# A change to a kernel

A Trainium2 kernel in raw Bass. Each change is traced through the code before it is run; then its result is given, and at the end why.

## The inputs

From the reference program:

~~~python
D_MODEL = 1024
BATCH = 1
SEQ = 256
DEPTH = 1
GRID_W = 64
CTX_LEN = 256
N_MIXERS = 2
A_HEADS = 4
A_DK = 128
A_DV = 256
N_DIR = 2
CHUNK = 64
D_FF = 2816
EPS = 1e-6
A_PROJ = 2 * A_HEADS * A_DK + A_HEADS * A_DV + D_MODEL + 2 * N_DIR * A_HEADS
N_A = sum(1 for i in range(DEPTH) if i % N_MIXERS == 0)
N_B = DEPTH - N_A
DEPTH_2 = 2
N_A_LAYERS = DEPTH_2 // 2
N_B_LAYERS = DEPTH_2 - N_A_LAYERS
N_SUBLAYERS = 3
GLA_HEADS = 4
GLA_DK = D_MODEL // 2 // GLA_HEADS
GLA_DV = D_MODEL // GLA_HEADS
GLA_GATE_RANK = 16
GLA_TAU = 16.0
GLA_CHUNK = 64
MLA_HEADS = 8
QK_NOPE = 128
QK_ROPE = 64
V_HEAD = 128
KV_LORA = 256
Q_LORA = 384
ROPE_THETA = 10000.0
Q_BLOCK = 128
MAX_POS_OFFSET = 1024
_drawn_inputs = setup_inputs
def setup_inputs(seed=0):
    out = dict(first_inputs(seed))
    for name, value in second_inputs(seed + 1).items():
        if name != "x":
            out[name + "_2"] = value
    return out
def setup_inputs(seed=0):
    import zlib
    import numpy as np
    out = dict(_drawn_inputs(seed))
    spreads = {}
    factors = {'g_ffn': 3.145,
     'a_head_gain': 5.197,
     'f_b_conv': 8.0,
     'kv_cond_b_2': 8.0,
     'mla_g_q_2': 3.983}
    for name, (base, spread) in spreads.items():
        noise = np.random.default_rng([zlib.crc32(name.encode()), seed]).standard_normal(out[name].shape)
        drawn = base * np.exp(spread * noise) if base else spread * noise
        out[name] = __import__('jax').numpy.asarray(drawn.astype(out[name].dtype))
    for name, factor in factors.items():
        out[name] = (out[name] * factor).astype(out[name].dtype)
    return out
~~~

## The kernel

This version passes the check below. Parts that the changes do not touch are left out, as marked.

~~~python
import concourse.bass as bass
from concourse import mybir
from contextlib import ExitStack
import numpy as np
D, SEQ, FF = 1024, 256, 2816
P = 128
DT = D // P
FT = FF // P
HEADS, DK, DV, CHUNK = 4, 128, 256, 64
MLA_HEADS, ROPE, Q_LORA = 8, 64, 384
EPS = 1e-6
TILES = 16
# ... lines 13 to 26 left out
FIRST_MODS = 16
# ... lines 28 to 54 left out
def build(nc, w_stream, m_stream, w_gup, xT, ctxT, c_cols, c_row, c2_row, cols_d, const_d,
# ... lines 56 to 58 left out
    LN_EXP = "natural_log_exp_and_others"
    ctx = ExitStack()
    with ctx:
        def sb(name, shape, dt=f32):
            return ctx.enter_context(nc.sbuf_tensor(name, shape, dt))
        sems = {}
        def sem(name):
            if name not in sems:
                sems[name] = ctx.enter_context(nc.semaphore(name))
            return sems[name]
# ... lines 69 to 75 left out
        hhi, hlo = hh[:, :, 0], hh[:, :, 1]
        con = sb("con", [P, N_CONST])
        cb = sb("cb", [P, D])
        T = sb("T", [P, 4, SEQ])
# ... lines 80 to 83 left out
        rd = sb("rd", [P, 2, SEQ])
        lnt = sb("lnt", [P, SEQ])
        rstd = sb("rstd", [P, 2, SEQ])
        junk = rstd[:].rearrange("p a b -> p (a b)")
# ... lines 88 to 94 stand in the diff
        rr = sb("rr", [P, len(ROW_NORMS)])
        cols = sb("cols", [P, N_COLS])
        mod = sb("mod", [P, N_MOD])
        modc = sb("modc", [P, FIRST_MODS])
        ccol = sb("ccol", [P, DT, 2])
        scol = sb("scol", [P, DT, 2])
        coef = sb("coef", [P, 16, DT])
        eps = sb("eps", [P, 1])
        def at(name, kb, shape, dt=f32):
            return nc.alloc_sbuf_tensor_at(name, shape, dt, offset=base + int(kb * 1024))
# ... lines 105 to 110 left out
        gfin = at("gfin", 0, [P, D])
        GU = at("GU", 0, [P, 2, 2, SEQ])
        XN = at("XN", 4, [P, D])
# ... lines 114 to 126 stand in the diff
        LB = at("LB", 12, [P, HEADS, SEQ])
        EB = at("EB", 16, [P, HEADS, SEQ])
        EN = at("EN", 20, [P, HEADS, SEQ])
        GV = at("GV", 24, [P, 2, D])
        SR = at("SR", 32, [P, DT, SEQ])
        GKU = at("GKU", 40, [P, HEADS, SEQ])
# ... lines 133 to 161 left out
        banks = ctx.enter_context(nc.psum_tensor("bank", [P, 8, 512], f32))
        bank = [banks[:, b] for b in range(8)]
        block = ctx.enter_context(nc.Block())
        def col(name, j=0, n=None):
            a, w = COL[name]
            return cols[:, a + j:a + j + (n or 1)]
# ... lines 168 to 170 left out
        ident, ones = cst("ident"), cst("ones")
# ... lines 172 to 191 left out
        def act_split(act, c):
            if c >= N_CHUNKS:
                return
            act.wait_ge(s_raw[c % RAW_SLOTS], 16 * (c // RAW_SLOTS + 1))
            if c >= HI_SLOTS:
                act.wait_ge(s_pe, c - HI_SLOTS + 1)
            nc.scalar.activation(w_hi(c, 0, CW), raw[:, c % RAW_SLOTS], ACT.Copy).then_inc(s_hi, 1)
        def dve_split(dve, c):
# ... lines 200 to 203 left out
            nc.vector.tensor_tensor(w_lo(c, 0, CW), raw[:, c % RAW_SLOTS], w_hi(c, 0, CW).bitcast(f32),
                                    ALU.subtract).then_inc(s_lo, 1)
        def mm(out, lhsT, rhs, start):
            return nc.tensor.matmul(out, lhsT, rhs, start=start, stop=True, skip_group_check=True)
# ... lines 208 to 227 left out
        s_h = sem("input_tile_split")
        s_hhi = sem("input_tile_rounded")
        def pe_pair(pe, c, bk, hi=hhi, lo=hlo, last=True, wait=None, between=None):
            pe.wait_ge(s_lo, c + 1)
            for m in range(2):
                if m and between:
                    between()
                for k in range(DT):
                    if m == 0 and wait is not None:
                        pe.wait_ge(s_h, wait + k + 1)
                    ins = mm3(bank[bk][:, m * SEQ:(m + 1) * SEQ], c, m * DT + k, hi[:, k], lo[:, k], k == 0)
            if last:
                ins.then_inc(s_pe, 1)
        def pe_first_chunks(pe, u0, parts):
            for k in range(DT):
                pe.wait_ge(s_h, u0 + k + 1)
# ... lines 244 to 259 left out
            return bank[2 * t + h][:]
        def out_ready(stage, t, h):
            i = 2 * t + h
# ... lines 263 to 271 stand in the diff
        TAIL = [(i, n) for i in range(4) for n in range(2)]
        HEAD_TAIL = [(0, 0), (1, 0), (2, 0), (0, 1), (1, 1), (2, 1), (3, 0), (3, 1)]
        def pe_out_last(pe, c0, k0, hi, lo, order=TAIL, first=lambda: None, second=lambda: None, mid=None):
            for i, n in order:
# ... lines 276 to 280 left out
                for g in range(2):
                    if (i, n, g) == (3, 1, 1) and mid is not None:
                        mid()
                    k = k0 + 2 * n + g
                    ins = mm3w(out_bank(t, h), c0 + n, g * D + h * 512, tok(hi, k, t), tok(lo, k, t), False)
                if i == 3:
                    ins.then_inc(s_pe, 1)
# ... lines 288 to 295 stand in the diff
            if table:
                act.preload_act_table_set(LN_EXP)
            for j in range(NORMS[n]):
                if wait is not None:
                    act.wait_ge(*wait(j))
                if n and j == 0:
                    act.wait_ge(s_stat, n)
                nc.scalar.activation(sq(n)[:, j], src(j), ACT.Square).then_inc(s_sq, 1)
        def pe_stat(pe, n):
            before = sum(NORMS[:n])
            if n:
                pe.wait_ge(s_ln, n)
            for j in range(NORMS[n]):
                pe.wait_ge(s_sq, before + j + 1)
                ins = mm(bank[7][:, (n % 2) * SEQ:(n % 2 + 1) * SEQ], ones, sq(n)[:, j], j == 0)
            ins.then_inc(s_stat, 1)
        def act_rstd(act, n, dim):
            act.wait_ge(s_stat, n + 1)
            if n:
                act.wait_ge(s_rstd, n)
            nc.scalar.activation(lnt[:], bank[7][:, (n % 2) * SEQ:(n % 2 + 1) * SEQ], ACT.Ln, bias=eps[:, 0:1],
                                 scale=1.0 / dim).then_inc(s_ln, 1)
            act.wait_ge(s_ln, n + 1)
            nc.scalar.activation(rstd[:, n % 2], lnt[:], ACT.Exp, scale=-0.5).then_inc(s_rstd, 1)
        def rs(n):
            return rstd[:, n % 2]
        s_vstep = sem("vector_step")
        vsteps = [0]
        def link(dve, ins):
            vsteps[0] += 1
            ins.then_inc(s_vstep, 1)
            dve.wait_ge(s_vstep, vsteps[0])
        s_astep = sem("scalar_step")
        asteps = [0]
        def alink(act, ins):
            asteps[0] += 1
            ins.then_inc(s_astep, 1)
            act.wait_ge(s_astep, asteps[0])
# ... lines 334 to 338 left out
        def dve_modulate(dve, n, A, sh, stage, src, hi=hhi, lo=hlo):
            u0 = U[stage]
            dve.wait_ge(s_rstd, n + 1)
            for j in range(DT + 1):
                if j < DT:
                    if u0 or j >= 3:
                        dve.wait_ge(s_h, u0 + max(j - 2, 0))
                    nc.vector.scalar_tensor_tensor(out=T[:, j % 3], in0=src[:, j], scalar=A(j), in1=rs(n),
                                                   op0=ALU.mult, op1=ALU.mult).then_inc(s_t, 1)
                if j:
                    k = j - 1
                    dve.wait_ge(s_hhi, u0 + k + 1)
                    nc.vector.scalar_tensor_tensor(out=lo[:, k], in0=T[:, k % 3], scalar=sh(k),
                                                   in1=hi[:, k].bitcast(f32), op0=ALU.add,
                                                   op1=ALU.subtract).then_inc(s_h, 1)
        def act_modulate(act, sh, stage, hi=hhi):
            t0 = MODULATED[stage]
            for j in range(DT):
                act.wait_ge(s_t, t0 + j + 1)
                nc.scalar.activation(hi[:, j], T[:, j % 3], ACT.Identity, bias=sh(j)).then_inc(s_hhi, 1)
        U, _n = {}, 0
# ... lines 360 to 398 left out
        def pe_pre(pe, pre, t, halves=(0, 1)):
            for half in halves:
                pe.wait_ge(s_xn, 4 * PRES.index(pre) + 2 * t + half + 1)
                for j in range(4 * half, 4 * half + 4):
# ... lines 403 to 406 left out
                    nc.tensor.transpose(turned(t, j), XN[:, j * P:(j + 1) * P], ident).then_inc(s_tpn, 1)
        def pe_turn_out(pe, t):
            for j in range(DT):
                if j % 4 == 0:
                    pe.wait_ge(s_xu, XU["f4"] + 2 * t + j // 4 + 1)
                nc.tensor.transpose(bank[(6, 4)[t] + j // 4][:, (j % 4) * P:(j % 4 + 1) * P],
                                    X[:, t, j * P:(j + 1) * P], ident).then_inc(s_tpn, 1)
# ... lines 414 to 416 left out
        def dve_half(dve, n):
# ... lines 418 to 422 left out
            nc.vector.tensor_scalar(uu[:, n:n + 1], ss[:, n, 0:1], 1.0 / D, EPS, ALU.mult, ALU.add).then_inc(s_uu, 1)
        def act_row_rstd(act, n, src, wait, out=False, between=None):
# ... lines 425 to 440 left out
            nc.scalar.activation(rr[:, n:n + 1], rl[:, n:n + 1], ACT.Exp, scale=-0.5).then_inc(s_rr, 1)
        def act_boundary(act, stage):
            pre = NEXT[stage]
            act.preload_act_table_set(LN_EXP)
            for t in range(2):
# ... lines 446 to 461 left out
                else:
                    act.wait_ge(s_tpn, turned_from(None) + 8 * t + 8)
                    nc.scalar.activation(OUT[:, 4:8, t * P:(t + 1) * P], four(bank[(7, 5)[t]][:]),
                                         ACT.Copy).then_inc(s_fo, 1)
# ... lines 466 to 469 left out
        def act_scaled(act, name, t, tiles):
# ... lines 471 to 473 left out
            for j in tiles:
                act.wait_ge(s_tpn, p0 + bank_turned(t, j))
                ins = nc.scalar.activation(TX[:, j], turned(t, j), ACT.Identity, bias=mod[:, m0 + j:m0 + j + 1],
                                           scale=coef[:, q, j:j + 1])
# ... lines 478 to 603 left out
        def dve_mod_unit(dve, u):
# ... lines 605 to 608 left out
            nc.vector.scalar_tensor_tensor(out=unit_row(u), in0=unit_row(u), scalar=1.0,
                                           in1=(cb if u < COND_UNITS else cb2)[:],
                                           op0=ALU.mult, op1=ALU.mult, accum_out=mod[:, a:a + 1]).then_inc(s_mused, 1)
        def mods(dve, n):
            for _ in range(n):
                dve_mod_unit(dve, units[0])
                units[0] += 1
        def dve_mod_bias(dve, a, b):
            dve.wait_ge(s_mused, b - FIRST_MODS)
            link(dve, nc.vector.tensor_tensor(mod[:, a:b], mod[:, a:b], cols[:, a:b], ALU.add))
# ... lines 619 to 622 left out
        def dve_gate_coef(dve, stage):
            if stage in PLAIN:
                a = 16 if stage == "lstm" else 40
                dve.wait_ge(s_mused, a + 8 - FIRST_MODS)
                nc.vector.tensor_tensor(mod[:, a:a + 8], mod[:, a:a + 8], cols[:, a:a + 8], ALU.add).then_inc(s_cgo, 1)
# ... lines 628 to 631 left out
            nc.vector.scalar_tensor_tensor(out=coef[:, POST_COEF[stage]], in0=mod[:, a:a + DT], scalar=w,
                                           in1=ng(layer, sub, 1), op0=ALU.mult, op1=ALU.mult).then_inc(s_cgo, 1)
        def dve_pre_coef(dve, pre):
            _, at_, q = PRE[pre]
            if pre == "f0":
                g = col("g_ffn", 0, 8)
            elif pre == "kv":
                g = col("kv_g", 0, DT)
            else:
                layer, sub = {"f1": (0, 0), "gla": (0, 1), "f2": (0, 2), "f3": (1, 0), "mla": (1, 1), "f4": (1, 2)}[pre]
                g = ng(layer, sub, 0)
            dve_coef_pre(dve, q, at_, g)
# ... lines 644 to 657 left out
        def pe_ffn(pe, f):
            c0, name = C_FFN[f], f"f{f}"
            pe.wait_ge(s_lo, c0 + 2)
            for t in range(2):
                for k in range(DT):
                    pe.wait_ge(s_h, second_ready(name, k) if t else first_ready(name, k))
# ... lines 664 to 699 left out
            if f == 3:
                pe.wait_ge(s_h, U["kv"] + 4)
# ... lines 702 to 726 left out
        def act_ffn(act, f, rows=lambda t: None, after=()):
# ... lines 728 to 730 left out
            nc.scalar.activation(TW[:, 0], bank[4][:], ACT.Copy).then_inc(s_ub, 1)
# ... lines 732 to 736 left out
            nc.scalar.activation(TW[:, 1], bank[5][:], ACT.Copy).then_inc(s_ub, 1)
# ... lines 738 to 744 left out
            for t in range(FT):
# ... lines 746 to 748 left out
                else:
# ... lines 750 to 753 left out
                    nc.scalar.activation(GU[:, t % 2], banks[:, b:b + 2, SEQ:], ACT.Copy).then_inc(s_part, 1)
                    act_split(act, c0 + t + 3)
                    act.wait_ge(s_add, ADDS * f + t - 1)
                if f == 0:
                    w = conv_columns(t)
                    nc.scalar.activation(CG, gate, ACT.Identity, bias=w[3], scale=w[1]).then_inc(s_cstep, 1)
# ... lines 760 to 763 left out
                nc.scalar.activation(hid_hi[:, t], T[:, t % 3], ACT.Copy).then_inc(s_hidhi, 1)
                rows(t)
            for d in range(FT // 2 - 1):
# ... lines 767 to 769 left out
                if d == 3 and f == 0:
                    act.wait_ge(s_gft, 1)
                    for h in range(2):
                        nc.scalar.activation(gfin[:, h * 512:(h + 1) * 512], bank[6 + h][:], ACT.Copy)\
# ... lines 774 to 780 stand in the diff
            c0, after = C_FFN[f], dict(after)
            def rest(t):
                dve.wait_ge(s_hidhi, FT * f + t + 1)
                nc.vector.tensor_tensor(hid_lo[:, t], T[:, t % 3], hid_hi[:, t].bitcast(f32),
                                        ALU.subtract).then_inc(s_hid, 1)
            for t in range(FT):
# ... lines 787 to 799 left out
                if f == 0:
# ... lines 801 to 804 left out
                    nc.vector.scalar_tensor_tensor(out=CG[:, 64:256], in0=gate[:, 0:192], scalar=w[0], in1=CG[:, 64:256],
                                                   op0=ALU.mult, op1=ALU.add).then_inc(s_cstep, 1)
                    dve.wait_ge(s_cstep, 2 * t + 2)
                    nc.vector.scalar_tensor_tensor(out=CG[:, 0:192], in0=gate[:, 64:256], scalar=w[2], in1=CG[:, 0:192],
                                                   op0=ALU.mult, op1=ALU.add).then_inc(s_conv, 1)
# ... lines 810 to 812 left out
                if t == 0:
                    dve.wait_ge(s_h, U["kv"] + 4 if f == 3 else U[f"f{f}"] + 11)
# ... lines 815 to 818 left out
                nc.vector.tensor_tensor(T[:, t % 3], SG[:, t % 3], value, ALU.mult).then_inc(s_prod, 1)
# ... lines 820 to 834 left out
        s_cb = sem("c_rows_silu")
        s_eps = sem("eps_set")
        s_qk, s_vb = sem("qk_bank_read"), sem("v_bank_read")
# ... lines 838 to 853 stand in the diff
            for k in range(DT):
                pe.wait_ge(s_lo, k + 1)
                for g in range(4):
                    mm(bank[g][:], c4[:, k], w_hi(k, g * 512, (g + 1) * 512), k == 0)
                    ins = mm(bank[g][:], c4[:, k], w_lo(k, g * 512, (g + 1) * 512), False)
# ... lines 859 to 883 left out
            for n, hi, lo in ((1, hhi, hlo), (0, chi, clo)):
                for k in range(DT):
                    if n == 0:
                        pe.wait_ge(s_h, U["ctx"] + k + 1)
# ... lines 888 to 902 left out
            def rows(h):
                if h:
                    pe.wait_ge(s_e, EXPS * h - 1)
                for d in range(2):
                    q = (d * 4 + h) * P
                    ins = mm(bank[2][:, d * SEQ:(d + 1) * SEQ], cst("sel")[0:36, q:q + P], mt[:], True)
                ins.then_inc(s_bc, 1)
            def scores(h):
                if h:
                    pe.wait_ge(s_p, 2 * h)
                for st in range(4):
# ... lines 914 to 955 stand in the diff
            rows(0)
            for st in range(4):
                ins = nc.tensor.transpose(bank[1][:, st * 36:(st + 1) * 36], ut[:, st * P:(st + 1) * P],
                                          ident[0:36, 0:36])
            for t in range(2):
                ins = nc.tensor.transpose(bank[1][:, (4 + t) * 36:(5 + t) * 36], th[:, t * P:(t + 1) * P],
                                          ident[0:36, 0:36])
            ins.then_inc(s_uT, 1)
# ... lines 964 to 1001 stand in the diff
            act.wait_ge(s_in[0], 16)
            nc.scalar.activation(scol[:], ccol[:], ACT.Silu).then_inc(s_scol, 1)
            act.wait_ge(s_scol, 1)
            act.wait_ge(s_eps, 1)
            for n in range(2):
                nc.scalar.activation(c4[:, :, 2 * n:2 * n + 1], scol[:, :, n:n + 1], ACT.Copy).then_inc(s_c4h, 1)
# ... lines 1008 to 1021 left out
            for g in range(4):
                nc.scalar.activation(mrow[:, g * 512:(g + 1) * 512], bank[g][0:4], ACT.Copy).then_inc(s_mrow, 1)
# ... lines 1024 to 1027 left out
            act_rstd(act, N_CTX, D)
            act_modulate(act, lambda j: modc[:, j:j + 1], "ctx", chi)
            act.wait_ge(s_xt, 1)
            for t in range(2):
                nc.scalar.activation(xrow(t, 1), out_bank(t, 1), ACT.Copy).then_inc(s_xc, 1)
# ... lines 1033 to 1039 stand in the diff
                    act_split(act, c + j + 2)
                if j == 6:
                    values_read(0)
                if j == 4:
                    act.wait_ge(s_gr, 1)
                    alink(act, nc.scalar.activation(ga[:], gf[:], ACT.Abs))
                    alink(act, nc.scalar.activation(ga[:], ga[:], ACT.Exp, scale=-1.0))
                    nc.scalar.activation(ga[:], ga[:], ACT.Ln, bias=1.0).then_inc(s_ga, 1)
                if j == 6:
                    act.wait_ge(s_gr, 2)
                    nc.scalar.activation(gb[:], ga[:], ACT.Exp, scale=-1.0).then_inc(s_ga, 1)
            def decay(h, d):
# ... lines 1052 to 1069 stand in the diff
                    nc.scalar.activation(hhi[:, j], T[:, j % 2], ACT.Copy).then_inc(s_hhi, 1)
            act.wait_ge(s_uc, 1)
# ... lines 1072 to 1110 stand in the diff
        def dve_lstm(dve):
            c = C_LSTM
            nc.vector.memset(eps[:], EPS)
            nc.vector.memset(c4[:].bitcast(f32), 0.0).then_inc(s_eps, 1)
# ... lines 1115 to 1137 left out
            for j in range(2):
                dve.wait_ge(s_pe, c + j + 1)
                nc.vector.tensor_copy(flat(Q[:, 2 * j:2 * j + 2]), bank[4 + j][:]).then_inc(s_qk, 1)
            dve_modulate(dve, N_CTX, cq(0), lambda j: modc[:, j:j + 1], "ctx", XC, chi, clo)
            nc.vector.memset(gf[:], 0.0)
            dve.wait_ge(s_xt, 1)
            for t in range(2):
# ... lines 1145 to 1150 stand in the diff
            nc.vector.tensor_copy(gi[0:4], g_all[0:4])
            nc.vector.tensor_copy(two(gi[32:36]), two(g_all[32:36])[:, :, ::-1])
            nc.vector.tensor_copy(gf[0:4], g_all[64:68])
            nc.vector.tensor_copy(two(gf[32:36]), two(g_all[96:100])[:, :, ::-1]).then_inc(s_gr, 1)
            mods(dve, 2)
            for j in range(2):
                dve_split(dve, c + 3 + j + 2)
                dve.wait_ge(s_pe, c + 3 + j + 1)
                for n in range(2):
                    a = 2 + 2 * j + n
# ... lines 1161 to 1167 stand in the diff
            link(dve, nc.vector.tensor_tensor_scan(g_all[0:36], ones[0:36, 0:1].to_broadcast([36, 512]), gf[:], 0.0,
                                                   ALU.mult, ALU.add))
            link(dve, nc.vector.tensor_tensor(gi[:], gi[:], g_all[0:36], ALU.subtract))
            link(dve, nc.vector.tensor_tensor_scan(gf[:], gi[:], gi[:], 0.0, ALU.max, ALU.max))
            nc.vector.tensor_tensor(ga[:], gf[:], g_all[0:36], ALU.add).then_inc(s_gr, 1)
# ... lines 1173 to 1176 left out
            mods(dve, 2)
            dve_split(dve, c + 7)
            mods(dve, 2)
            dve_split(dve, c + 8)
            dve.wait_ge(s_ga, 2)
            nc.vector.tensor_copy(th[0:4], gb[0:4, SEQ:])
# ... lines 1183 to 1192 stand in the diff
            dve.wait_ge(s_uT, 1)
            nc.vector.tensor_copy(flat(uc[:]), bank[1][:, 0:216]).then_inc(s_uc, 1)
            mods(dve, 2)
            dve_split(dve, c + 10)
            dve.wait_ge(s_uc, 1)
            madd = cst("madd").rearrange("p (d s t) -> p d s t", d=2, s=2)
# ... lines 1199 to 1207 stand in the diff
                                                       in1=madd[:, d, st], op0=ALU.add, op1=ALU.add)\
                            .then_inc(s_arg, 1)
            def weighted(h):
                dve.wait_ge(s_s, h + 1)
                for n, d in enumerate((1, 0)):
                    dve.wait_ge(s_e, EXPS * h + 3 * (n + 1))
                    for b in range(2):
# ... lines 1215 to 1243 stand in the diff
                    nc.vector.tensor_tensor(hlo[:, j], T[:, v], hhi[:, j].bitcast(f32), ALU.subtract)\
                        .then_inc(s_h, 1)
            dve.wait_ge(s_in[5], 16)
            exponents(0)
            mods(dve, 2)
            dve_gate_coef(dve, "lstm")
# ... lines 1250 to 1283 stand in the diff
        def act_swiglu(act, f):
            stage = f"f{f}"
            def rows(t):
                if f == 3 and t == 1:
                    act.dma_start(CG.bitcast(i32), pos_d.partition_broadcast(P)).then_inc(s_pos, 16)
            act_ffn(act, f, rows, {7: lambda: act_cos_sin(act)} if f == 3 else ())
            act_boundary(act, stage)
        def bias(dve, stage):
# ... lines 1292 to 1324 left out
        def pe_gla(pe):
            c = C_GLA
            pe.wait_ge(s_lo, c + 2)
            for t in range(2):
                for k in range(DT):
                    pe.wait_ge(s_h, second_ready("gla", k) if t else first_ready("gla", k))
# ... lines 1331 to 1373 left out
            def updates(h):
# ... lines 1375 to 1377 left out
                for n in range(3):
                    half = slice(64 * (n % 2), 64 * (n % 2) + 64)
                    ins = mm(upd(n), kut[h % 2][half, n // 2], GV[half, n // 2, h * DV:(h + 1) * DV], n < 2)
                ins.then_inc(s_upd, 1)
            def output(h):
                pe.wait_ge(s_attr, h + 1)
                pe.wait_ge(s_st, 3 * h + 3)
                if h >= 2:
                    pe.wait_ge(s_y, 2 * HEADS + 2 * h - 2)
# ... lines 1387 to 1395 left out
            def out_chunk(j):
                pe.wait_ge(s_lo, c + 14 + j)
                pe.wait_ge(s_h, U["gla_y"] + 2 * j + 2)
                if j < 2:
                    pe_out_chunk(pe, c + 13 + j, 2 * j, hhi, hlo, j == 0)
# ... lines 1401 to 1426 left out
            pe.wait_ge(s_y, 4 * HEADS - 2)
# ... lines 1428 to 1430 left out
        flat = lambda x: x.rearrange("p a b -> p (a b)")
        def act_gla(act):
# ... lines 1433 to 1437 left out
            nc.scalar.activation(GV[:, 0, 0:512], bank[4][:], ACT.Copy).then_inc(s_gvb, 1)
            act_split(act, c + 3)
            act.wait_ge(s_pe, c + 2)
            nc.scalar.activation(GV[:, 1, 0:512], bank[5][:], ACT.Copy).then_inc(s_gvb, 1)
# ... lines 1442 to 1444 left out
            for h in range(HEADS):
                nc.scalar.activation(LA[:, h], bank[4 + h // 2][:, (h % 2) * SEQ:(h % 2 + 1) * SEQ], ACT.Identity,
                                     bias=col("b_gla", h)).then_inc(s_zr, 1)
# ... lines 1448 to 1450 left out
            nc.scalar.activation(LB[:], LB[:], ACT.Ln, bias=1.0).then_inc(s_gln, 1)
# ... lines 1452 to 1498 left out
        def dve_gla(dve):
# ... lines 1500 to 1560 left out
            def finish_head(h):
                dve.wait_ge(s_rstd, N_GHEAD + h + 1)
                dve.wait_ge(s_r, 4)
                dve.wait_ge(s_h, U["gla_y"] + 2 * h)
                for v in range(2):
                    ins = nc.vector.scalar_tensor_tensor(out=T[:, v], in0=gla_bank(h)[:, v * SEQ:(v + 1) * SEQ],
                                                         scalar=col("g_out", v), in1=rs(N_GHEAD + h),
                                                         op0=ALU.mult, op1=ALU.mult)
                link(dve, ins)
                for v in range(2):
                    nc.vector.tensor_tensor(T[:, v], T[:, v], SR[:, 2 * h + v], ALU.mult).then_inc(s_y, 1)
                for v in range(2):
                    j = 2 * h + v
                    dve.wait_ge(s_hhi, U["gla_y"] + j + 1)
                    nc.vector.tensor_tensor(hlo[:, j], T[:, v], hhi[:, j].bitcast(f32), ALU.subtract)\
                        .then_inc(s_h, 1)
# ... lines 1577 to 1611 left out
        def act_latent(act, l0, n, hi=lhi):
# ... lines 1613 to 1615 left out
        def dve_latent(dve, l0, n, norm, g, srcs, hi=lhi, lo=llo):
# ... lines 1617 to 1713 left out
        def dve_kv(dve):
# ... lines 1715 to 1727 left out
            for h in range(4):
                rows = slice(32 * h, 32 * h + 32)
# ... lines 1730 to 1801 left out
        def act_mla(act):
# ... lines 1803 to 1812 left out
            def exponentials(h):
                act.wait_ge(s_mxx, h + 1)
                for qb in range(2):
                    s = SC[:, h % 2, qb * P:qb * P + P * (qb + 1)]
                    ins = nc.scalar.activation(s, s, ACT.Exp, bias=mx[:, h % 2, qb:qb + 1],
                                               accum_out=sm[:, h % 2, qb:qb + 1])
# ... lines 1819 to 1834 left out
        def dve_mla(dve):
# ... lines 1836 to 1854 left out
            def rest_head(h):
                dve.wait_ge(s_hhi, U["mla_y"] + h + 1)
                nc.vector.tensor_tensor(hlo[:, h], mla_out(h), hhi[:, h].bitcast(f32), ALU.subtract).then_inc(s_h, 1)
# ... lines 1858 to 1922 left out
        def _(sp):
            sp.dma_start(ccol[:], c_cols).then_inc(s_in[0], 16)
            unit = [0]
            def rows(n):
                for u in range(unit[0], min(n, N_UNITS)):
                    if unit_ahead(u) is not None:
                        sp.wait_ge(s_mused, unit_ahead(u) + 1)
                    sp.dma_start(unit_row(u), m_stream[u]).then_inc(s_mod[unit_slot(u)], 16)
                    unit[0] = u + 1
# ... lines 1932 to 1987 left out
        at, w = CON[name]
# ... lines 1989 to 1999 left out
    for st in range(2):
# ... lines 2001 to 2009 left out
def kernel(**inputs):
# ... lines 2011 to 2018 left out
    for n, row in enumerate((0, 32, 64, 96)):
# ... lines 2020 to 2048 left out
    rows = np.concatenate([w_mod[:, FIRST_MODS * P:].T, v["cond_w_2"][0].T, v["kv_cond_w_2"].T, v["cond_w_2"][1].T])
# ... lines 2050 to 2076 left out
~~~

## The check

Each version is built for the chip and then run in the instruction-level simulator with its race detector on. The run must end, and the outputs must be finite and agree with the reference within bounds. A version can fail by a data race, a semaphore race, a deadlock, NaN or inf, wrong values, a read of memory that it has not written, or a refusal by the build. The simulator fills memory that was never written with NaN and refuses most reads of bytes that still belong to an earlier tile. The race detector takes semaphore waits and drains, with what follows from them, as order. Queue order serves between TensorE's matmuls and transposes, except in the row-tile case below; on another engine it does not order a compute instruction's write after an earlier compute instruction's read, whatever the distance. It also counts as data races, when nothing orders them, two engines on one PSUM bank and 32-partition quadrant, reads included; two matmuls from different row tiles of one tiling mode into one bank and quadrant; and two Pool instructions in which different Q7 cores both read or both write the same 16 partitions, the cores being counted from each operand's start partition. A wait on an engine's compute instruction covers its earlier compute instructions. Most reads of SBUF or PSUM bytes last written under another tensor's name are refused, padding included.

## Change 1, to the kernel above

~~~diff
--- before.py
+++ after.py
@@ -88,7 +88,8 @@
         arena = sb("arena", [P, 68 * 256])
         base = nc.sbuf_base - 68 * 1024
         uc = sb("uc", [P, 6, 36])
-        den = sb("den", [P, HEADS, 2, 2])
+        den = sb("den", [P, 2 * HEADS, 2])
+        yr = sb("yr", [P, 2 * HEADS, 3])
         ss = sb("ss", [P, len(ROW_NORMS), 2])
         uu = sb("uu", [P, len(ROW_NORMS)])
         rl = sb("rl", [P, len(ROW_NORMS)])
@@ -114,13 +115,14 @@
         khi = at("khi", 52, [P, DT, SEQ], f32r)
         klo = at("klo", 60, [P, DT, SEQ], f32r)
         OUT = at("OUT", 52, [P, DT, SEQ])
+        YA, YB = at("YA", 0, [P, 2, DV]), at("YB", 2, [P, 2, DV])
         chi = at("chi", 8, [P, DT, SEQ], f32r)
         OS = at("OS", 8, [P, DT, SEQ])
         clo = at("clo", 16, [P, DT, SEQ], f32r)
         EF = [at("EF0", 54, [P, 2, 4, SEQ]), at("EF1", 16, [P, 2, 4, SEQ])]
         Q = at("Q", 24, [P, HEADS, SEQ])
         K = at("K", 28, [P, HEADS, 2 * SEQ])
-        V = at("V", 36, [P, 4, D])
+        V = at("V", 36, [P, 4, HEADS, DV + 1])
         GQ = at("GQ", 0, [P, HEADS, SEQ])
         GK = at("GK", 4, [P, HEADS, SEQ])
         LA = at("LA", 8, [P, HEADS, SEQ])
@@ -263,9 +265,11 @@
             return (s_pe, OUT_LAST[stage] + 1) if i == 3 else (s_yb, 3 * STAGES.index(stage) + i + 1)
         def tok(buf, k, t):
             return buf[:, k, t * P:(t + 1) * P]
-        def pe_out_chunk(pe, c, k0, hi, lo, first):
+        def pe_out_chunk(pe, c, k0, hi, lo, first, fourth=None):
             for g in range(2):
                 for t, h in GROUPS:
+                    if fourth is not None and (t, h, g) == (1, 1, 0):
+                        pe.wait_ge(*fourth)
                     ins = mm3w(out_bank(t, h), c, g * D + h * 512, tok(hi, k0 + g, t), tok(lo, k0 + g, t),
                                first and g == 0)
             ins.then_inc(s_pe, 1)
@@ -288,8 +292,8 @@
                 elif n:
                     ins.then_inc(s_yb, 1)
         s_sq, s_stat, s_rstd, s_ln = sem("squares"), sem("mean_square"), sem("rstd"), sem("log_mean_square")
-        NORMS = [8, 8] + [2] * 4 + [2] * 4 + [2] + [3]
-        N_X1, N_CTX, N_LSTM, N_GHEAD, N_KVL, N_QL = 0, 1, 2, 6, 10, 11
+        NORMS = [8, 8] + [2] * 4 + [2] + [3]
+        N_X1, N_CTX, N_GHEAD, N_KVL, N_QL = 0, 1, 2, 6, 7
         def sq(n):
             return SQF if n < N_KVL else SQL
         def act_squares(act, n, src, wait=None, table=True):
@@ -774,7 +778,7 @@
                             .then_inc(s_gfin, 1)
                 if d in after:
                     after[d]()
-        UP_UNITS = [[3, 2, 2, 1, 1] + [1, 0, 1, 1, 0] * 3 + [1, 0], [2, 1] + [1] * 20, [2, 1] + [1] * 20,
+        UP_UNITS = [[2, 1, 1, 0, 1] + [1, 0, 1, 1, 0] * 3 + [1, 0], [2, 1] + [1] * 20, [2, 1] + [1] * 20,
                     [2, 1] + [1] * 20, [0] + [1] * 8 + [0] * 13]
         DOWN_UNITS = [[2, 1, 2, 1, 2, 1, 2, 2, 2, 0, 0]] + [[2, 1, 2, 1, 2, 1, 2, 1, 1, 0, 0]] * 3 + [[0] * 11]
         def dve_ffn(dve, f, after_up=lambda t: None, after=()):
@@ -838,16 +842,18 @@
         s_gr = sem("gates_read")
         s_ga, s_gd = sem("gate_exp_ln"), sem("gate_rows")
         s_uT, s_uc = sem("u_columns"), sem("u_columns_read")
-        s_os, s_ad, s_sg = sem("o_bank_read"), sem("denominators_abs"), sem("o_sigmoid")
-        s_rc, s_rb = sem("denominators_inverted"), sem("inverse_rows_turned")
+        s_os, s_sg = sem("o_bank_read"), sem("o_sigmoid")
         s_s = sem("qk_scores")
         s_arg, s_e = sem("decay_exponents"), sem("decay_weights")
-        s_p, s_den = sem("weighted_scores"), sem("denominators")
-        s_gw2, s_num = sem("normalised_scores"), sem("numerators")
+        s_p, s_num, s_rc = sem("weighted_scores"), sem("head_rows"), sem("denominators_inverted")
+        s_y0, s_y1, s_yr = sem("first_direction_scaled"), sem("directions_added"), sem("head_rows_rstd")
+        s_yn, s_yt = sem("head_rows_normalised"), sem("head_rows_turned")
         s_y = sem("gated_tile")
         EXPS = 6
-        def head_bank(h):
-            return bank[(6, 4)[h % 2]]
+        def row_bank(t, d):
+            return bank[4 + 2 * t + d]
+        def turned_bank(h):
+            return bank[3 if h < HEADS - 1 else 4]
         def pe_lstm(pe):
             c = C_LSTM
             pe.wait_ge(s_c4, 1)
@@ -914,42 +920,34 @@
                     ins = mm(bank[st // 2][:, (st % 2) * SEQ:(st % 2 + 1) * SEQ], K[:, h, st * P:(st + 1) * P],
                              Q[:, h], True)
                 ins.then_inc(s_s, 1)
-            def denominators(h):
+            def head_rows(h, t):
+                if h:
+                    pe.wait_ge(s_y1, 2 * h + t - 1)
                 for n, d in enumerate((1, 0)):
                     pe.wait_ge(s_p, 2 * h + n + 1)
-                    if h and n == 0:
-                        pe.wait_ge(s_ad, h)
+                    keys_of = [st for st in range(4) if st < 2 or (st - 2 >= t if d else st - 2 <= t)]
+                    for st in keys_of:
+                        ins = mm(row_bank(t, d)[:, 0:DV + 1], EF[h % 2][:, d, st, t * P:(t + 1) * P], V[:, st, h],
+                                 st == 0)
+                ins.then_inc(s_num, 1)
+            def turn_head(h):
+                pe.wait_ge(s_yn, 2 * h + 2)
+                if h:
+                    pe.wait_ge(s_y, 2 * h)
+                for v in range(2):
                     for t in range(2):
-                        at = 4 * t + 2 * d
-                        for st in range(4):
-                            ins = mm(bank[3][:, at:at + 2], EF[h % 2][:, d, st, t * P:(t + 1) * P], ones[:, 0:2],
-                                     st == 0)
-                ins.then_inc(s_den, 1)
-            def inverse_rows(h):
-                pe.wait_ge(s_rc, h + 1)
-                if h >= 2:
-                    pe.wait_ge(s_y, 2 * h - 2)
-                for d in range(2):
-                    for t in range(2):
-                        ins = nc.tensor.transpose(head_bank(h)[:, d * SEQ + t * P:d * SEQ + (t + 1) * P],
-                                                  den[:, h, t, d:d + 1].to_broadcast([P, P]), ident)
-                ins.then_inc(s_rb, 1)
-            def numerators(h):
-                pe.wait_ge(s_gw2, h + 1)
-                for v in range(2):
-                    for st in range(4):
-                        ins = mm(head_bank(h)[:, v * SEQ:(v + 1) * SEQ], V[:, st, h * DV + v * P:h * DV + (v + 1) * P],
-                                 EF[h % 2][:, 0, st], st == 0)
-                ins.then_inc(s_num, 1)
+                        ins = nc.tensor.transpose(turned_bank(h)[:, v * SEQ + t * P:v * SEQ + (t + 1) * P],
+                                                  YB[:, t, v * P:(v + 1) * P], ident)
+                ins.then_inc(s_yt, 1)
             def output_gate(j):
                 if j:
                     pe.wait_ge(s_os, j)
-                pe_pair(pe, c + 9 + j, 5)
+                pe_pair(pe, c + 9 + j, 3)
             def out_chunk(j):
                 pe.wait_ge(s_lo, c + 14 + j)
                 pe.wait_ge(s_h, U["lstm_y"] + 2 * j + 2)
                 if j < 2:
-                    pe_out_chunk(pe, c + 13 + j, 2 * j, hhi, hlo, j == 0)
+                    pe_out_chunk(pe, c + 13 + j, 2 * j, hhi, hlo, j == 0, None if j else (s_y, 2 * HEADS - 2))
             pe.wait_ge(s_in[5], 16)
             pe.wait_ge(s_gd, 1)
             pe.wait_ge(s_vb, 4)
@@ -964,38 +962,34 @@
             values(3)
             pe.wait_ge(s_uc, 1)
             scores(0)
-            pe.wait_ge(s_vb, 8)
             output_gate(0)
             rows(1)
             output_gate(1)
-            denominators(0)
             scores(1)
-            inverse_rows(0)
+            pe.wait_ge(s_vb, 8)
+            head_rows(0, 0)
+            head_rows(0, 1)
+            output_gate(2)
             rows(2)
-            output_gate(2)
-            numerators(0)
-            denominators(1)
             scores(2)
-            pe_stat(pe, N_LSTM)
-            inverse_rows(1)
+            head_rows(1, 0)
+            head_rows(1, 1)
+            rows(3)
             output_gate(3)
-            numerators(1)
-            rows(3)
-            denominators(2)
             scores(3)
-            pe_stat(pe, N_LSTM + 1)
-            inverse_rows(2)
-            numerators(2)
-            denominators(3)
-            pe_stat(pe, N_LSTM + 2)
-            inverse_rows(3)
+            head_rows(2, 0)
+            head_rows(2, 1)
+            pe.wait_ge(s_os, 4)
+            turn_head(0)
+            head_rows(3, 0)
+            turn_head(1)
+            head_rows(3, 1)
+            turn_head(2)
             out_chunk(0)
-            numerators(3)
-            pe.wait_ge(s_os, 4)
-            pe.wait_ge(s_y, 2 * HEADS - 2)
+            turn_head(3)
+            out_chunk(1)
+            pe.wait_ge(s_y1, 2 * HEADS)
             pe_gate_row(pe, "lstm", (5, 6))
-            pe_stat(pe, N_LSTM + 3)
-            out_chunk(1)
             pe_out_last(pe, c + 15, 4, hhi, hlo, HEAD_TAIL, lambda: out_chunk(2), lambda: out_chunk(3))
         def act_lstm(act):
             c = C_LSTM
@@ -1033,7 +1027,8 @@
             def values_read(half):
                 act.wait_ge(s_pe, c + 7 + 2 * half)
                 for b in (1, 3):
-                    nc.scalar.activation(V[:, b, half * 512:(half + 1) * 512], bank[b + 4 * half][:], ACT.Copy)\
+                    nc.scalar.activation(V[:, b, 2 * half:2 * half + 2, 0:DV],
+                                         bank[b + 4 * half][:].rearrange("p (h v) -> p h v", h=2), ACT.Copy)\
                         .then_inc(s_vb, 1)
             for j in range(9):
                 if j > 1:
@@ -1052,18 +1047,29 @@
                 e = EF[h % 2]
                 act.wait_ge(s_arg, 4 * h + 4)
                 if h >= 2:
-                    act.wait_ge(*((s_gw2, h - 1) if d else (s_num, h - 1)))
+                    act.wait_ge(s_num, 2 * h - 2)
                 for st in range(2):
                     nc.scalar.activation(e[:, d, st], bank[2][:, d * SEQ:(d + 1) * SEQ], ACT.Exp,
                                          bias=uc[:, st, 32 * d + h:32 * d + h + 1]).then_inc(s_e, 1)
                 nc.scalar.activation(e[:, d, 2:4], e[:, d, 2:4], ACT.Exp).then_inc(s_e, 1)
             def gate_read(j):
-                act_split(act, c + 9 + j + 2)
                 act.wait_ge(s_pe, c + 9 + j + 1)
-                nc.scalar.activation(flat(OS[:, 2 * j:2 * j + 2]), bank[5][:], ACT.Copy).then_inc(s_os, 1)
-            def magnitudes(h):
-                act.wait_ge(s_den, h + 1)
-                nc.scalar.activation(flat(den[:, h]), bank[3][:, 0:8:2], ACT.Abs).then_inc(s_ad, 1)
+                nc.scalar.activation(flat(OS[:, 2 * j:2 * j + 2]), bank[3][:], ACT.Copy).then_inc(s_os, 1)
+            def first_direction(h, t):
+                u = 2 * h + t
+                act.wait_ge(s_rc, u + 1)
+                if h:
+                    act.wait_ge(s_yn, u - 1)
+                nc.scalar.activation(YA[:, t], row_bank(t, 0)[:, 0:DV], ACT.Identity,
+                                     scale=den[:, u, 0:1]).then_inc(s_y0, 1)
+            def rows_rstd(h, t):
+                u = 2 * h + t
+                act.wait_ge(s_y1, u + 1)
+                alink(act, nc.scalar.activation(junk[:, t * DV:(t + 1) * DV], YA[:, t], ACT.Square,
+                                                accum_out=yr[:, u, 0:1]))
+                alink(act, nc.scalar.activation(yr[:, u, 1:2], yr[:, u, 0:1], ACT.Ln, bias=eps[:, 0:1],
+                                                scale=1.0 / DV))
+                nc.scalar.activation(yr[:, u, 2:3], yr[:, u, 1:2], ACT.Exp, scale=-0.5).then_inc(s_yr, 1)
             def round_head(h):
                 for j in (2 * h, 2 * h + 1):
                     act.wait_ge(s_y, j + 1)
@@ -1072,39 +1078,46 @@
             decay(0, 1)
             decay(0, 0)
             values_read(1)
+            act_split(act, c + 11)
             gate_read(0)
             decay(1, 1)
             decay(1, 0)
+            act_split(act, c + 12)
             gate_read(1)
-            magnitudes(0)
+            first_direction(0, 0)
+            first_direction(0, 1)
+            rows_rstd(0, 0)
+            rows_rstd(0, 1)
+            act_split(act, c + 13)
             gate_read(2)
-            def squares(h, table=False):
-                act_squares(act, N_LSTM + h, lambda j: head_bank(h)[:, j * SEQ:(j + 1) * SEQ],
-                            lambda j: (s_num, h + 1), table)
-            squares(0)
-            magnitudes(1)
             decay(2, 1)
             decay(2, 0)
-            act_rstd(act, N_LSTM, DV)
+            act_split(act, c + 14)
+            first_direction(1, 0)
+            first_direction(1, 1)
+            rows_rstd(1, 0)
+            rows_rstd(1, 1)
+            act_split(act, c + 15)
+            decay(3, 1)
+            decay(3, 0)
             gate_read(3)
             act.wait_ge(s_os, 4)
             nc.scalar.activation(OS[:], OS[:], ACT.Sigmoid).then_inc(s_sg, 1)
-            squares(1, True)
-            magnitudes(2)
-            decay(3, 1)
-            decay(3, 0)
-            act_rstd(act, N_LSTM + 1, DV)
+            act.preload_act_table_set(LN_EXP)
+            first_direction(2, 0)
+            first_direction(2, 1)
             round_head(0)
-            act_split(act, c + 15)
-            squares(2)
-            magnitudes(3)
-            act_rstd(act, N_LSTM + 2, DV)
+            rows_rstd(2, 0)
+            rows_rstd(2, 1)
+            first_direction(3, 0)
+            act_split(act, c + 16)
             round_head(1)
-            act_split(act, c + 16)
-            squares(3)
-            act_rstd(act, N_LSTM + 3, DV)
+            first_direction(3, 1)
             round_head(2)
+            rows_rstd(3, 0)
+            rows_rstd(3, 1)
             act_split(act, c + 17)
+            act.wait_ge(s_arg, 4 * HEADS)
             act_gate_row(act, "lstm", (5, 6))
             round_head(HEADS - 1)
             act_split(act, c + 18)
@@ -1145,6 +1158,7 @@
                 nc.vector.tensor_copy(xrow(t, 0), out_bank(t, 0)).then_inc(s_xc, 1)
             two = lambda x: x.rearrange("p (a b) -> p a b", a=2)
             dve.wait_ge(s_cb, 1)
+            mods(dve, 4)
             dve_split(dve, c + 4)
             dve.wait_ge(s_pe, c + 3)
             link(dve, nc.vector.tensor_scalar(g_all[:], bank[7][:], col("b_gate"), None, ALU.add))
@@ -1161,7 +1175,7 @@
                     nc.vector.tensor_scalar(K[:, 2 * j:2 * j + 2, (1 - n) * SEQ:(2 - n) * SEQ],
                                             bank[4 + a % 3][:].rearrange("p (m t) -> p m t", m=2),
                                             DK ** -0.5, None, ALU.mult).then_inc(s_qk, 1)
-                mods(dve, 3)
+                mods(dve, 2)
             dve.wait_ge(s_ga, 1)
             link(dve, nc.vector.scalar_tensor_tensor(out=gf[:], in0=gf[:], scalar=0.0, in1=ga[:], op0=ALU.min,
                                                      op1=ALU.subtract))
@@ -1183,10 +1197,12 @@
             nc.vector.tensor_copy(th[32:36], gb[32:36, SEQ:][:, ::-1]).then_inc(s_gd, 1)
             mods(dve, 2)
             def values_read(half):
+                if half == 0:
+                    nc.vector.memset(V[:, :, :, DV:], 1.0)
                 dve.wait_ge(s_pe, c + 7 + 2 * half)
                 for b in (0, 2):
-                    nc.vector.tensor_copy(V[:, b, half * 512:(half + 1) * 512], bank[b + 4 * half][:])\
-                        .then_inc(s_vb, 1)
+                    nc.vector.tensor_copy(V[:, b, 2 * half:2 * half + 2, 0:DV],
+                                          bank[b + 4 * half][:].rearrange("p (h v) -> p h v", h=2)).then_inc(s_vb, 1)
             values_read(0)
             mods(dve, 2)
             dve_split(dve, c + 9)
@@ -1199,9 +1215,9 @@
             def exponents(h):
                 e = EF[h % 2]
                 dve.wait_ge(s_bc, h + 1)
+                if h >= 2:
+                    dve.wait_ge(s_num, 2 * h - 2)
                 for d in (1, 0):
-                    if h >= 2:
-                        dve.wait_ge(*((s_gw2, h - 1) if d else (s_num, h - 1)))
                     for st in range(2):
                         nc.vector.scalar_tensor_tensor(out=e[:, d, 2 + st], in0=bank[2][:, d * SEQ:(d + 1) * SEQ],
                                                        scalar=uc[:, 2 + st, 32 * d + h:32 * d + h + 1],
@@ -1215,29 +1231,34 @@
                         e = flat(EF[h % 2][:, d, 2 * b:2 * b + 2])
                         ins = nc.vector.tensor_tensor(e, e, bank[b][:], ALU.mult)
                     ins.then_inc(s_p, 1)
-            def invert(h):
-                dve.wait_ge(s_ad, h + 1)
-                link(dve, nc.vector.tensor_tensor(den[:, h], den[:, h], uc[:, 4:6, h:36:32], ALU.max))
-                nc.vector.reciprocal(den[:, h], den[:, h]).then_inc(s_rc, 1)
-            def normalise(h):
-                e = EF[h % 2]
-                dve.wait_ge(s_rb, h + 1)
-                for d in range(2):
-                    row = head_bank(h)[:, d * SEQ:(d + 1) * SEQ].rearrange("p (a t) -> p a t", a=1)
-                    ins = nc.vector.tensor_tensor(e[:, d], e[:, d], row.to_broadcast([P, 4, SEQ]), ALU.mult)
-                link(dve, ins)
-                nc.vector.tensor_tensor(e[:, 0], e[:, 0], e[:, 1], ALU.add).then_inc(s_gw2, 1)
-            def finish_head(h):
-                dve.wait_ge(s_rstd, N_LSTM + h + 1)
+            def invert(h, t):
+                u = 2 * h + t
+                dve.wait_ge(s_num, u + 1)
+                n = banks[:, 4 + 2 * t:6 + 2 * t, DV]
+                link(dve, nc.vector.tensor_tensor(den[:, u], n, uc[:, 4 + t, h:36:32], ALU.max))
+                link(dve, nc.vector.scalar_tensor_tensor(out=den[:, u], in0=n, scalar=-1.0, in1=den[:, u],
+                                                         op0=ALU.mult, op1=ALU.max))
+                nc.vector.reciprocal(den[:, u], den[:, u]).then_inc(s_rc, 1)
+            def directions(h, t):
+                u = 2 * h + t
+                dve.wait_ge(s_y0, u + 1)
+                nc.vector.scalar_tensor_tensor(out=YA[:, t], in0=row_bank(t, 1)[:, 0:DV], scalar=den[:, u, 1:2],
+                                               in1=YA[:, t], op0=ALU.mult, op1=ALU.add).then_inc(s_y1, 1)
+            def normalise(h, t):
+                u = 2 * h + t
+                dve.wait_ge(s_yr, u + 1)
+                if h:
+                    dve.wait_ge(s_yt, h)
+                nc.vector.tensor_scalar(YB[:, t], YA[:, t], yr[:, u, 2:3], None, ALU.mult).then_inc(s_yn, 1)
+            def gated(h):
+                dve.wait_ge(s_yt, h + 1)
                 dve.wait_ge(s_sg, 1)
                 dve.wait_ge(s_h, U["lstm_y"] + 2 * h)
                 for v in range(2):
-                    ins = nc.vector.scalar_tensor_tensor(out=T[:, v], in0=head_bank(h)[:, v * SEQ:(v + 1) * SEQ],
-                                                         scalar=col("gain", 2 * h + v), in1=rs(N_LSTM + h),
-                                                         op0=ALU.mult, op1=ALU.mult)
-                link(dve, ins)
-                for v in range(2):
-                    nc.vector.tensor_tensor(T[:, v], T[:, v], OS[:, 2 * h + v], ALU.mult).then_inc(s_y, 1)
+                    nc.vector.scalar_tensor_tensor(out=T[:, v], in0=turned_bank(h)[:, v * SEQ:(v + 1) * SEQ],
+                                                   scalar=col("gain", 2 * h + v), in1=OS[:, 2 * h + v],
+                                                   op0=ALU.mult, op1=ALU.mult).then_inc(s_y, 1)
+            def rest_head(h):
                 for v in range(2):
                     j = 2 * h + v
                     dve.wait_ge(s_hhi, U["lstm_y"] + j + 1)
@@ -1250,34 +1271,58 @@
             values_read(1)
             dve_split(dve, c + 11)
             weighted(0)
-            mods(dve, 2)
+            mods(dve, 1)
             exponents(1)
+            mods(dve, 1)
+            weighted(1)
+            invert(0, 0)
+            directions(0, 0)
+            invert(0, 1)
+            directions(0, 1)
             dve_split(dve, c + 12)
-            mods(dve, 2)
-            invert(0)
-            weighted(1)
-            normalise(0)
+            normalise(0, 0)
+            normalise(0, 1)
+            exponents(2)
+            mods(dve, 1)
+            weighted(2)
+            invert(1, 0)
+            directions(1, 0)
+            invert(1, 1)
+            directions(1, 1)
+            exponents(3)
+            normalise(1, 0)
+            normalise(1, 1)
             dve_split(dve, c + 13)
-            exponents(2)
-            invert(1)
+            weighted(3)
+            invert(2, 0)
+            mods(dve, 1)
+            directions(2, 0)
+            invert(2, 1)
+            directions(2, 1)
+            gated(0)
+            invert(3, 0)
+            rest_head(0)
+            gated(1)
+            normalise(2, 0)
+            normalise(2, 1)
+            directions(3, 0)
+            invert(3, 1)
+            gated(2)
+            directions(3, 1)
+            rest_head(1)
             dve_split(dve, c + 14)
-            normalise(1)
-            weighted(2)
-            exponents(3)
-            finish_head(0)
-            invert(2)
-            normalise(2)
-            weighted(3)
+            normalise(3, 0)
+            normalise(3, 1)
+            rest_head(2)
+            mods(dve, 1)
             dve_split(dve, c + 15)
-            finish_head(1)
-            invert(3)
-            normalise(3)
-            finish_head(2)
+            mods(dve, 1)
+            gated(HEADS - 1)
+            dve_mod_bias(dve, 24, 40)
+            dve_pre_coef(dve, "f0")
+            rest_head(HEADS - 1)
             dve_split(dve, c + 16)
             dve_split(dve, c + 17)
-            dve_mod_bias(dve, 24, 40)
-            dve_pre_coef(dve, "f0")
-            finish_head(HEADS - 1)
             dve_split(dve, c + 18)
         def pe_swiglu(pe, f):
             pe_ffn(pe, f)
~~~

### Trace

**1. Hunks.**
- `den` becomes `[P, 8, 2]`, and `yr` `[P, 8, 3]` is new.
- `YA` is placed at 0 KiB and `YB` at 2 KiB. `V` becomes `[P, 4, 4, 257]` at 36 KiB.
- `pe_out_chunk` gains a wait, `fourth`.
- `NORMS` loses four entries, so `N_GHEAD, N_KVL, N_QL` become 2, 6, 7.
- `UP_UNITS[0]` shrinks by 4.
- Semaphores `s_num, s_y0, s_y1, s_yr, s_yn, s_yt` are introduced or renamed. `s_ad, s_den, s_rb, s_gw2` go.
- PE: `head_rows` writes banks 4 to 7, `turn_head` writes bank 3 (bank 4 for head 3), and the output gates move to bank 3.
- ACT: `first_direction` and `rows_rstd` replace magnitudes and squares, and the splits are spread out.
- DVE: `invert`, `directions`, `normalise`, `gated` and `rest_head` replace `invert`, `normalise` and `finish_head`. The `mods` calls move and the call order is new.

**2. Space for `V`.** 4 × 4 × 257 × 4 = 16448 bytes. 36 × 1024 + 16448 = 53312, which is 64 bytes past 52 KiB. `EF0` starts at 54 KiB (55296), so it is clear. `OUT` and `khi` start at 52 KiB. Whether another LSTM buffer sits at 52 KiB depends on left-out lines, so nothing is concluded from it. `YA` and `YB` are 2 KiB each and end at 2 and 4 KiB, and they do not meet each other.

**3. Column of ones.** `nc.vector.memset(V[:, :, :, DV:], 1.0)` runs before DVE's `s_vb` increments, and PE waits `s_vb` 8 before `head_rows(0, 0)`. A wait on a compute instruction covers that engine's earlier compute instructions, so the ones have landed. Each product is 257 columns, 1028 bytes, inside one 2 KiB bank.

**4. Norm counts.** For `N_GHEAD` = 2, `pe_stat` waits `s_ln` 2 and `before` = 16. The removed norms took 8 squares and 4 rstd counts together with their waits. The parity of `N_GHEAD` (6 to 2), `N_KVL` (10 to 6) and `N_QL` (11 to 7) is unchanged, so the halves of bank 7 alternate as before.

**5. Modulation units.** Changed LSTM calls before: 3 + 3 + 2 + 2 = 10. After: 4 + 2 + 2 + six single calls = 14. `UP_UNITS[0]` starts 3+2+2+1+1 = 9 and now 2+1+1+0+1 = 5. Plus 4 and minus 4 balance. `dve_mod_bias(dve, 24, 40)` waits `s_mused` 24, and at least 28 units are issued by then. The SP order that feeds four units before `dve_split(c + 4)` is left out.

**6. Denominators.** `invert` takes `max(n, floor)`, then `max(-n, previous)`, which equals `max(|n|, floor)`. Each step is linked. `n` is the only PSUM tensor input of its instruction.

**7. Bank sharing, heads 0 and 1.** For u = 0, PE increments `s_num` to 1, DVE reads banks 4 and 5 and increments `s_rc`, and only then does ACT read bank 4. DVE's `directions` reads bank 5 after `s_y0` 1. `invert(0, 1)` touches banks 6 and 7. PE rewrites banks 4 and 5 for `head_rows(1, 0)` after `s_y1` 1, which follows both readers. Bank 3 passes from gate to turned head behind `s_os` 4. No collision appears here.

**8. `YA` and `YB` reuse.** For u = 2 ACT waits `s_yn` 1, so `normalise(0, 0)` has read `YA[:, 0]`. `normalise(1, 0)` waits `s_yt` 1, so PE has read `YB`. Both reuses are closed.

**9. ACT around the middle.** After `gate_read(3)` and the sigmoid, ACT runs `first_direction(2, *)`, `round_head(0)`, `rows_rstd(2, *)`, `first_direction(3, 0)`, `act_split(c + 16)`, `round_head(1)`, `first_direction(3, 1)`. `round_head(0)` waits `s_y` 1 and 2 from `gated(0)`, which DVE issues just after `directions(2, 1)`. `directions(2, 1)` itself waits `s_y0` 6, which ACT has already given. `HI_SLOTS` is left out. Whatever it is, the split cannot lift the DVE count examined next.

**10. Is the wait inherited by `gated` met in the new call order?** The old `finish_head(h)` had `dve.wait_ge(s_h, U["lstm_y"] + 2 * h)` among its opening waits and ended with the two `hlo` subtractions that add 2 to `s_h`. The change cuts it in two. `gated(h)` keeps the wait, and `rest_head(h)` holds the subtractions with `.then_inc(s_h, 1)`. So `gated(h)` requires `rest_head(0)` to `rest_head(h - 1)` to have completed. Writing U for `U["lstm_y"]`:
- `gated(0)` waits U + 0, which is met.
- `rest_head(0)` waits `s_hhi` from `round_head(0)` and brings `s_h` to U + 2.
- `gated(1)` waits U + 2, which is met.
- `normalise(2, 0)`, `normalise(2, 1)`, `directions(3, 0)` and `invert(3, 1)` do not touch `s_h`.
- `gated(2)` waits U + 4, while `s_h` is at U + 2.
- `directions(3, 1)` and then `rest_head(1)` stand behind it.

The increments to U + 3 and U + 4 come from `rest_head(1)`, on the same DVE stream, behind the wait.

**11. Can anything else lift `s_h`?** All printed increments are the DVE `lo` and `hlo` subtractions: `dve_modulate`, `finish_head` or `rest_head`, and `rest_head` in MLA. ACT's rounding increments `s_hhi`. Later stages' increments are also on DVE, behind the block. Could U be set low, leaving a surplus? The passing code uses U + 2h before overwriting `T[:, 0]` and `T[:, 1]`, which the previous head's subtraction reads. PE's `out_chunk(j)` waits U + 2j + 2 for two new tiles each. Both uses fit an exact base and no slack of two. The Trainium skill's PSUM page describes the VectorE queue as strict FIFO, so `rest_head(1)` cannot pass the blocked wait.

**12. Who stalls with it.** `gated(2)` never raises `s_y` to 6. PE's `out_chunk(0)` waits `s_y` 6 before bank 3, and ACT's `round_head(2)` waits `s_y` 5. DVE waits on its own later instruction, and PE and ACT wait on DVE.

**13. Remaining calls.** `gated(3)` waits U + 6 and comes after `rest_head(2)`, so only the third call is misplaced. The same wait guards T: without it `gated(2)` would overwrite the products that `rest_head(1)` still has to read.

**14. Weighing.** The circular wait on `s_h` is certain on every schedule. The 64 bytes past 52 KiB and the SP feed order are only possible troubles resting on unseen lines. The forecast is a hang in the LSTM section, with DVE stuck at `gated(2)`.

Verdict before the run: it deadlocks (chance of passing: 3 in 100).

### Result

The version deadlocked.

~~~text
DeadlockException: Deadlock detected!
simulate(): machine quiescent with 51 timeline(s) still parked — deadlock:
  core 0 I-10928: parked on SemWait { wait: SyncWait { sync_type: semaphore, id: 112, ant_name: Some("input_tile_split"), wait_mode: sem_ge_imm, wait_value: Some(20), wait_reg: None }, receive_overhead_ns: 7 }
  core 0 I-1162: parked on SemWait { wait: SyncWait { sync_type: semaphore, id: 190, ant_name: Some("gated_tile"), wait_mode: sem_ge_imm, wait_value: Some(6), wait_reg: None }, receive_overhead_ns: 29 }
[cut]
~~~

## Trying a fix

Step 10 found it: input_tile_split at 20 is U + 4 in gated(2), ahead of rest_head(1); gated_tile at 6 is PE's wait in out_chunk(0), step 12. ACT's act_split(c + 16) would close a like cycle if HI_SLOTS is 3, so round_head(1) goes first.

~~~diff
--- before.py
+++ after.py
@@ -1111,6 +1111,6 @@
             rows_rstd(2, 1)
             first_direction(3, 0)
+            round_head(1)
             act_split(act, c + 16)
-            round_head(1)
             first_direction(3, 1)
             round_head(2)
@@ -1308,7 +1308,7 @@
             directions(3, 0)
             invert(3, 1)
+            rest_head(1)
             gated(2)
             directions(3, 1)
-            rest_head(1)
             dve_split(dve, c + 14)
             normalise(3, 0)
~~~

round_head(1) needs gated(1) and first_direction(3, 0), both already supplied, so rest_head(1) raises s_h to U + 4 before gated(2) asks for it and T is free. first_direction(3, 1) needs only invert(3, 1) and normalise(2, 0) or later, which precede both moved calls. Left as risks are the 64 bytes of V past 52 KiB, the early memset of its ones and the unit stream, all resting partly on unseen lines. Chance of passing: 84 in 100.

The patched version passed the check.

The run confirms the order `rest_head(1)`, `gated(2)`; the patched version was not run on a chip. The fault is cured, while `gated(2)` gives up its place ahead of `rest_head(1)`. The `act_split(act, c + 16)` hunk rests on left-out `HI_SLOTS` and was not tested alone, so its need is unproven. "normalise(2, 0) or later" is inexact: `act.wait_ge(s_yn, u - 1)` with u = 7 asks for 6, which `normalise(2, 1)` gives. `round_head(1)` does not need `first_direction(3, 0)`: its only waits are `s_y` 3 and 4, which `gated(1)` gives.

## Why change 1 failed

An engine that takes its instructions in order cannot meet a wait whose increments stand behind it in its own stream. This follows from the code and the Trainium skill's statement that the VectorE queue is strict FIFO. In the passing kernel `finish_head` held both the wait and the increments, so each `finish_head` ended before the next began. A chip would hang too; that is not run.

The trace in hindsight. The forecast was right, and for the real cause. Step 10 decided it, and step 12 holds for the PE wait that the message shows.

Step 11 inferred from usage that the base carries no slack; the printed 20 = 16 + 4 agrees with that. Steps 2 and 5 left two doubts on left-out lines: `V` ending at 53312, 64 bytes past 52 KiB, and the SP feed before `dve_split(dve, c + 4)`. The patched version keeps both, so in the simulator neither is a fault. Step 9 left `HI_SLOTS` open, and the run does not settle it, because the patch also put `round_head(1)` ahead of that split.

To carry over. When a function that both waits on a semaphore and increments it is split so that the halves can be interleaved, list the new call order on that engine and check that no wait needs an increment that is issued behind it, directly or through another engine's wait. If the wait also guards buffer slots, count the slots against how many heads are then open.
